# Attention phase: division of the softmax-weight scaling of the probability tiles between GpSimd and ScalarE, with its schedule entries and semaphores

A Trainium2 kernel in raw Bass, reviewed for correctness before it was run.

## The reference

~~~python
import jax
import jax.numpy as jnp
from jax import lax
import numpy as np
D_MODEL = 1024
BATCH = 1
SEQ = 2048
DEPTH = 1
DEC_BATCH = 8
DEC_SEQ = 8
PAST_LEN = 2048
PAGE_SIZE = 128
HEAD_DIM = 64
A_HEADS = 6
A_WIDTH = A_HEADS * HEAD_DIM
DILATED = ((128, 1), (512, 4), (2048, 16))
MAX_WINDOW = 2048
BAND_BLOCK = 128
LRU_BLOCKS = 6
LRU_BLOCK_DIM = 64
LRU_WIDTH = LRU_BLOCKS * LRU_BLOCK_DIM
CONV_W = 4
LRU_C = 8.0
C_HEADS = 6
C_KDIM = 128
C_VDIM = 64
C_KWIDTH = C_HEADS * C_KDIM
C_VWIDTH = C_HEADS * C_VDIM
C_CHUNK = 64
MIX_WIDTH = A_WIDTH + LRU_WIDTH + C_VWIDTH
SPLIT_SIZES = (A_WIDTH, A_WIDTH, A_WIDTH, A_WIDTH, LRU_WIDTH, LRU_WIDTH, C_KWIDTH, C_KWIDTH, C_VWIDTH, C_VWIDTH)
IN_WIDTH = sum(SPLIT_SIZES)
RMS_EPS = 1e-6
kernel_name = 'hybrid_dilated_rglru_hgrn2_step'
def rmsnorm(x, g):
    xf = x.astype(jnp.float32)
    y = xf * lax.rsqrt(jnp.mean(xf * xf, axis=-1, keepdims=True) + RMS_EPS)
    return (y * g.astype(jnp.float32)).astype(x.dtype)
def split_columns(z):
    parts, start = [], 0
    for size in SPLIT_SIZES:
        parts.append(z[..., start:start + size])
        start += size
    return parts
def dilated_branch_prompt(q, k, v, window, dilation):
    b, s, h, dh = q.shape
    n_back = window // dilation
    m = s // dilation
    nb = -(-m // BAND_BLOCK)
    mp = nb * BAND_BLOCK
    def to_blocks(t):
        t = t.reshape(b, m, dilation, h, dh).transpose(0, 2, 1, 3, 4)
        t = jnp.pad(t, ((0, 0), (0, 0), (0, mp - m), (0, 0), (0, 0)))
        return t.reshape(b, dilation, nb, BAND_BLOCK, h, dh)
    def band(t):
        prev = jnp.pad(t, ((0, 0), (0, 0), (1, 0), (0, 0), (0, 0), (0, 0)))[:, :, :-1]
        return jnp.concatenate([prev, t], axis=3)
    qb = to_blocks(q)
    kband = band(to_blocks(k))
    vband = band(to_blocks(v))
    scores = jnp.einsum('brnqhd,brnkhd->brnhqk', qb, kband,
                        preferred_element_type=jnp.float32) * (dh ** -0.5)
    qi = jnp.arange(BAND_BLOCK)[:, None]
    ki = jnp.arange(2 * BAND_BLOCK)[None, :]
    dist = BAND_BLOCK + qi - ki
    blk = jnp.arange(nb)[:, None, None]
    valid = (dist >= 0) & (dist <= n_back) & ((blk > 0) | (ki >= BAND_BLOCK))
    scores = jnp.where(valid[:, None], scores, -jnp.inf)
    mx = jnp.max(scores, axis=-1, keepdims=True)
    p = jnp.exp(scores - mx)
    l = jnp.sum(p, axis=-1, keepdims=True)
    o = jnp.einsum('brnhqk,brnkhd->brnqhd', p, vband.astype(jnp.float32)) / jnp.swapaxes(l, 3, 4)
    lse = jnp.swapaxes((mx + jnp.log(l))[..., 0], 3, 4)
    def from_blocks(t):
        t = t.reshape(b, dilation, mp, *t.shape[4:])[:, :, :m]
        t = jnp.moveaxis(t, 1, 2)
        return t.reshape(b, s, *t.shape[3:])
    return from_blocks(o), from_blocks(lse)
def dilated_branch_sample(q, k_all, v_all, window, dilation, n_buf):
    t_len, dh = q.shape[1], q.shape[-1]
    n_back = window // dilation
    idx = n_buf + jnp.arange(t_len)[:, None] - dilation * jnp.arange(n_back + 1)[None, :]
    valid = idx >= 0
    idx = jnp.maximum(idx, 0)
    kg = jnp.take(k_all, idx, axis=1)
    vg = jnp.take(v_all, idx, axis=1)
    scores = jnp.einsum('bthd,btnhd->bthn', q, kg, preferred_element_type=jnp.float32) * (dh ** -0.5)
    scores = jnp.where(valid[:, None, :], scores, -jnp.inf)
    mx = jnp.max(scores, axis=-1, keepdims=True)
    p = jnp.exp(scores - mx)
    l = jnp.sum(p, axis=-1, keepdims=True)
    o = jnp.einsum('bthn,btnhd->bthd', p, vg.astype(jnp.float32)) / l
    return o, (mx + jnp.log(l))[..., 0]
def combine_by_denominator(branches):
    outs = jnp.stack([o for o, _ in branches], axis=0)
    lses = jnp.stack([l for _, l in branches], axis=0)
    wts = jax.nn.softmax(lses, axis=0)
    return jnp.sum(wts[..., None] * outs, axis=0)
def causal_conv(x_pad, conv_w, conv_b):
    s = x_pad.shape[1] - (CONV_W - 1)
    out = conv_b
    for j in range(CONV_W):
        out = out + x_pad[:, j:j + s] * conv_w[j]
    return out
def rg_lru(xc, h0, w_a, b_a, w_x, b_x, lam):
    bsz, s, _ = xc.shape
    xb = xc.reshape(bsz, s, LRU_BLOCKS, LRU_BLOCK_DIM)
    r = jax.nn.sigmoid(jnp.einsum('bshi,hij->bshj', xb, w_a).reshape(bsz, s, LRU_WIDTH).astype(jnp.float32)
                       + b_a.astype(jnp.float32))
    i = jax.nn.sigmoid(jnp.einsum('bshi,hij->bshj', xb, w_x).reshape(bsz, s, LRU_WIDTH).astype(jnp.float32)
                       + b_x.astype(jnp.float32))
    log_a = -LRU_C * r * jax.nn.softplus(-lam.astype(jnp.float32))
    a = jnp.exp(log_a)
    u = jnp.sqrt(-jnp.expm1(2.0 * log_a)) * (i * xc.astype(jnp.float32))
    def combine(e1, e2):
        a1, b1 = e1
        a2, b2 = e2
        return a1 * a2, a2 * b1 + b2
    a_cum, u_cum = lax.associative_scan(combine, (a, u), axis=1)
    h = a_cum * h0.astype(jnp.float32)[:, None] + u_cum
    return h, h[:, -1]
def hgrn2(q, k, v, logf, s0):
    bsz, s = q.shape[:2]
    L = min(C_CHUNK, s)
    nc = -(-s // L)
    pad = nc * L - s
    def chunks(t):
        t = jnp.pad(t, ((0, 0), (0, pad), (0, 0), (0, 0)))
        return t.reshape(bsz, nc, L, *t.shape[2:]).transpose(1, 0, 3, 2, 4)
    qc, kc, vc, fc = chunks(q), chunks(k), chunks(v), chunks(logf)
    causal = jnp.tril(jnp.ones((L, L), dtype=bool))
    def step(state, inp):
        qt, kt, vt, ft = inp
        bcum = jnp.cumsum(ft, axis=2)
        o_inter = jnp.einsum('bhld,bhdv->bhlv', qt * jnp.exp(bcum), state)
        diff = bcum[:, :, :, None, :] - bcum[:, :, None, :, :]
        decay = jnp.exp(jnp.where(causal[:, :, None], diff, -jnp.inf))
        attn = jnp.einsum('bhtd,bhtsd,bhsd->bhts', qt, decay, kt)
        o = o_inter + jnp.einsum('bhts,bhsv->bhtv', attn, vt)
        blast = bcum[:, :, -1:]
        new_state = (jnp.exp(blast[:, :, 0])[..., None] * state
                     + jnp.einsum('bhsd,bhsv->bhdv', kt * jnp.exp(blast - bcum), vt))
        return new_state, o
    s_fin, o = lax.scan(step, s0.astype(jnp.float32), (qc, kc, vc, fc))
    o = o.transpose(1, 0, 3, 2, 4).reshape(bsz, nc * L, C_HEADS, C_VDIM)[:, :s]
    return o, s_fin
def hybrid_layer(x, kv_buf, conv_buf, h0, s0, lb, norm_g, w_in, conv_w, conv_b,
                 w_a, b_a, w_x, b_x, lam, c_norm_g, w_out):
    bsz, s, _ = x.shape
    h = rmsnorm(x, norm_g)
    z = h @ w_in
    qa, ka, va, ga, xb, gb, qc, fc, ic, gc = split_columns(z)
    qa = qa.reshape(bsz, s, A_HEADS, HEAD_DIM)
    ka = ka.reshape(bsz, s, A_HEADS, HEAD_DIM)
    va = va.reshape(bsz, s, A_HEADS, HEAD_DIM)
    if kv_buf is None:
        branches = [dilated_branch_prompt(qa, ka, va, w, r) for (w, r) in DILATED]
        keep = min(MAX_WINDOW, s)
        k_state, v_state = ka[:, s - keep:], va[:, s - keep:]
    else:
        k_buf, v_buf = kv_buf
        n_buf = k_buf.shape[1]
        k_all = jnp.concatenate([k_buf.astype(ka.dtype), ka], axis=1)
        v_all = jnp.concatenate([v_buf.astype(va.dtype), va], axis=1)
        branches = [dilated_branch_sample(qa, k_all, v_all, w, r, n_buf) for (w, r) in DILATED]
        k_state, v_state = ka, va
    o_a = combine_by_denominator(branches).reshape(bsz, s, A_WIDTH) * jax.nn.silu(ga.astype(jnp.float32))
    x_pad = jnp.concatenate([conv_buf.astype(xb.dtype), xb], axis=1)
    xc = causal_conv(x_pad, conv_w, conv_b)
    hb, h_last = rg_lru(xc, h0, w_a, b_a, w_x, b_x, lam)
    o_b = hb * jax.nn.silu(gb.astype(jnp.float32))
    conv_state = x_pad[:, -(CONV_W - 1):]
    q = jax.nn.silu(qc.astype(jnp.float32)).reshape(bsz, s, C_HEADS, C_KDIM) * (C_KDIM ** -0.5)
    lbh = lb.reshape(C_HEADS, C_KDIM)
    g = lbh + (1.0 - lbh) * jax.nn.sigmoid(fc.astype(jnp.float32)).reshape(bsz, s, C_HEADS, C_KDIM)
    v = ic.astype(jnp.float32).reshape(bsz, s, C_HEADS, C_VDIM)
    oc, s_fin = hgrn2(q, 1.0 - g, v, jnp.log(g), s0)
    oc = oc * lax.rsqrt(jnp.mean(oc * oc, axis=-1, keepdims=True) + RMS_EPS)
    oc = (oc * c_norm_g.astype(jnp.float32).reshape(C_HEADS, C_VDIM)).reshape(bsz, s, C_VWIDTH)
    o_c = oc * jax.nn.silu(gc.astype(jnp.float32))
    mixed = jnp.concatenate([o_a, o_b, o_c], axis=-1).astype(x.dtype)
    y = x + mixed @ w_out
    return y, (k_state, v_state, conv_state, h_last, s_fin)
def setup_inputs(seed: int = 0) -> dict:
    key = jax.random.key(seed)
    ks = jax.random.split(key, 20)
    f32 = jnp.float32
    w_buf = min(MAX_WINDOW, PAST_LEN)
    nrm = lambda k, shape: jax.random.normal(k, shape, dtype=f32)
    return {
        'x_prompt': nrm(ks[0], (BATCH, SEQ, D_MODEL)),
        'x_sample': nrm(ks[1], (DEC_BATCH, DEC_SEQ, D_MODEL)),
        'cache_k_win': nrm(ks[2], (DEPTH, DEC_BATCH, w_buf, A_HEADS, HEAD_DIM)),
        'cache_v_win': nrm(ks[3], (DEPTH, DEC_BATCH, w_buf, A_HEADS, HEAD_DIM)),
        'state_conv': 0.5 * nrm(ks[4], (DEPTH, DEC_BATCH, CONV_W - 1, LRU_WIDTH)),
        'state_lru': 0.5 * nrm(ks[5], (DEPTH, DEC_BATCH, LRU_WIDTH)),
        'state_hgrn': 0.3 * nrm(ks[6], (DEPTH, DEC_BATCH, C_HEADS, C_KDIM, C_VDIM)),
        'norm_g': 1.0 + 0.02 * nrm(ks[7], (DEPTH, D_MODEL)),
        'w_in': nrm(ks[8], (DEPTH, D_MODEL, IN_WIDTH)) * D_MODEL ** -0.5,
        'conv_w': nrm(ks[9], (DEPTH, CONV_W, LRU_WIDTH)) * CONV_W ** -0.5,
        'conv_b': 0.01 * nrm(ks[10], (DEPTH, LRU_WIDTH)),
        'lru_w_a': nrm(ks[11], (DEPTH, LRU_BLOCKS, LRU_BLOCK_DIM, LRU_BLOCK_DIM)) * LRU_BLOCK_DIM ** -0.5,
        'lru_b_a': 0.01 * nrm(ks[12], (DEPTH, LRU_WIDTH)),
        'lru_w_x': nrm(ks[13], (DEPTH, LRU_BLOCKS, LRU_BLOCK_DIM, LRU_BLOCK_DIM)) * LRU_BLOCK_DIM ** -0.5,
        'lru_b_x': 0.01 * nrm(ks[14], (DEPTH, LRU_WIDTH)),
        'lru_lambda': jax.random.uniform(ks[15], (DEPTH, LRU_WIDTH), dtype=f32, minval=4.3, maxval=9.0),
        'hgrn_lb_logits': 0.1 * nrm(ks[16], (DEPTH, C_KWIDTH)),
        'hgrn_norm_g': 1.0 + 0.02 * nrm(ks[17], (DEPTH, C_VWIDTH)),
        'w_out': nrm(ks[18], (DEPTH, MIX_WIDTH, D_MODEL)) * MIX_WIDTH ** -0.5,
        'final_norm_g': 1.0 + 0.02 * nrm(ks[19], (D_MODEL,)),
    }
def reference(x_prompt, x_sample, cache_k_win, cache_v_win, state_conv, state_lru, state_hgrn,
              norm_g, w_in, conv_w, conv_b, lru_w_a, lru_b_a, lru_w_x, lru_b_x, lru_lambda,
              hgrn_lb_logits, hgrn_norm_g, w_out, final_norm_g):
    lb_w = jax.nn.softmax(hgrn_lb_logits.astype(jnp.float32), axis=0)
    lb_all = jnp.cumsum(lb_w, axis=0) - lb_w[0]
    bp = x_prompt.shape[0]
    xp, xs = x_prompt, x_sample
    sp, ss = [], []
    for l in range(DEPTH):
        lw = (norm_g[l], w_in[l], conv_w[l], conv_b[l], lru_w_a[l], lru_b_a[l], lru_w_x[l], lru_b_x[l],
              lru_lambda[l], hgrn_norm_g[l], w_out[l])
        xp, st_p = hybrid_layer(
            xp, None,
            jnp.zeros((bp, CONV_W - 1, LRU_WIDTH), dtype=xp.dtype),
            jnp.zeros((bp, LRU_WIDTH), dtype=jnp.float32),
            jnp.zeros((bp, C_HEADS, C_KDIM, C_VDIM), dtype=jnp.float32),
            lb_all[l], *lw)
        xs, st_s = hybrid_layer(
            xs, (cache_k_win[l], cache_v_win[l]), state_conv[l], state_lru[l], state_hgrn[l],
            lb_all[l], *lw)
        sp.append(st_p)
        ss.append(st_s)
    y_prompt = rmsnorm(xp, final_norm_g)
    y_sample = rmsnorm(xs, final_norm_g)
    k_win_prompt = jnp.stack([t[0] for t in sp])
    v_win_prompt = jnp.stack([t[1] for t in sp])
    k_win_sample = jnp.stack([t[0] for t in ss])
    v_win_sample = jnp.stack([t[1] for t in ss])
    conv_prompt = jnp.stack([t[2] for t in sp])
    conv_sample = jnp.stack([t[2] for t in ss])
    lru_prompt = jnp.stack([t[3] for t in sp])
    lru_sample = jnp.stack([t[3] for t in ss])
    hgrn_prompt = jnp.stack([t[4] for t in sp])
    hgrn_sample = jnp.stack([t[4] for t in ss])
    return (y_prompt, y_sample, k_win_prompt, v_win_prompt, k_win_sample, v_win_sample,
            conv_prompt, conv_sample, lru_prompt, lru_sample, hgrn_prompt, hgrn_sample)
_drawn_inputs = setup_inputs
def setup_inputs(seed=0):
    import zlib
    import numpy as np
    out = dict(_drawn_inputs(seed))
    spreads = {}
    factors = {'state_hgrn': 4.867,
     'lru_b_a': 21.791,
     'lru_b_x': 23.594,
     'hgrn_norm_g': 25.771,
     'final_norm_g': 8.0,
     'cache_k_win': 6.073,
     'cache_v_win': 4.733}
    for name, (base, spread) in spreads.items():
        noise = np.random.default_rng([zlib.crc32(name.encode()), seed]).standard_normal(out[name].shape)
        drawn = base * np.exp(spread * noise) if base else spread * noise
        out[name] = jnp.asarray(drawn.astype(out[name].dtype))
    for name, factor in factors.items():
        out[name] = (out[name] * factor).astype(out[name].dtype)
    return out
~~~

## The kernel before

This version passed the check below.

Parts that the change does not touch are left out, as marked.

~~~python
from contextlib import ExitStack, contextmanager
import itertools
import numpy as np
import concourse.bass as bass
from concourse import mybir
F32 = mybir.dt.float32
F32R = mybir.dt.float32r
I32 = mybir.dt.int32
ALU = mybir.AluOpType
ACT = mybir.ActivationFunctionType
AX_X = mybir.AxisListType.X
P = 128
D = 1024
KD = D // P
SEQ = 2048
NB, NT = 8, 8
NS = NB * NT
T = SEQ + NS
NTILE = SEQ // P
EPS = 1e-6
HD = 64
NH = 6
AW = NH * HD
WIN = 2048
IN_W = 4608
NF = 21
ZQ, ZK, ZGA, ZQC, ZFC = 0, 3, 6, 9, 15
TK, TV, TIC, TGC = 0, AW, 2 * AW, 3 * AW
TCOLS = 4 * AW
NEG = -1.0e30
BASE = 0
DILATED = ((128, 1), (512, 4), (2048, 16))
SCALE = HD ** -0.5
NC = DILATED[1][1]
# ... lines 35 to 60 left out
ROOM, ROOM_END = 17664, 229376
# ... lines 62 to 69 left out
FG = ((0, 512), (512, 384), (896, 384), (1280, 384), (1664, 448))
NFG = len(FG)
FW = FG[0][1]
TAIL = SEQ - FG[-1][0]
ZCH = [(kind, c) for kind in "qa" for c in range(3)]
FORDER = ([(kind, c) for c in range(3) for kind in "xg"] + [("k", c) for c in range(3)]
          + [s for h in range(NH) for s in (("f", h), ("c", h), ZCH[h])])
CK, CT = FORDER.index(("k", 0)), FORDER.index(("f", 0))
NFC = len(FORDER)
FCOL = {"q": 0, "k": 384, "a": 1152, "x": 1536, "g": 1920, "c": 2304, "f": 3072}
SKH, SKL, SQH, SQL = 0, AW, 2 * AW, 3 * AW
ZROW = {"q": ZQ, "k": ZK, "a": ZGA, "c": ZQC, "f": ZFC}
TGRP = ((3840, TIC), (4224, TGC), (768, TV))
TTILES = [(j * P, P) for j in range(NTILE)] + [(SEQ, NS)]
XTILES = len(TTILES)
NLRU = 3 * NFG
NHG = NH * NFG
HALVES = (64, 32, 16, 8, 4, 2, 1)
NL = len(HALVES)
NM = NL - 1
BURST = 3
NLEV = 4
HPLAN = {0: [("hu", 2), ("hpb", 2), ("htb", 2), ("hv", 2), ("hc1", 1), ("h1", 1), ("hm0", 1)],
# ... lines 93 to 97 left out
QUAD = 32
LOG_EXP = "natural_log_exp_and_others"
# ... lines 100 to 223 left out
def front(nc, sem, io, con, zf, zt, zs, mab, mt):
    NC3 = AW // P
    XPAD = 3 + SEQ
    PROWS, OROWS = NB * 3 + NB + 4 + 4, NB * 3 + 3 + 1 + NB
# ... lines 228 to 231 left out
    with ExitStack() as ctx:
# ... lines 233 to 240 left out
        NR = 2
# ... lines 242 to 251 left out
        NX, NN = 5, 3
# ... lines 253 to 272 left out
        RING = 9
# ... lines 274 to 281 left out
        bank = [ctx.enter_context(nc.psum_tensor(f"f_bank{b}", [P, 512], F32)) for b in range(3)]
        tps = [ctx.enter_context(nc.psum_tensor(f"f_tps{b}", [P, 512], F32)) for b in range(4)]
        op = ctx.enter_context(nc.psum_tensor("f_op", [P, 512], F32))
# ... lines 285 to 301 left out
        S = {n: sem("f_" + n) for n in names}
# ... lines 303 to 307 left out
        RT = 5
        FIRST_X = 4
# ... lines 310 to 313 left out
        KPACK = [(m * 4, min(m * 4 + 4, XTILES)) for m in range((XTILES + 3) // 4)]
        NKP = len(KPACK)
        TFIRST = (0, CK, None)
# ... lines 317 to 525 left out
        def _(pool):
            G = nc.gpsimd
# ... lines 528 to 603 left out
        def _(act):
            A = nc.scalar.activation
# ... lines 606 to 816 left out
        def _(dve):
            V = nc.vector
# ... lines 819 to 1300 left out
CLS = SEQ // NC
SB = CLS // P
QR = P // NC
LEAD = 11
def class_masks(V, link, near_d, far_d, low, cnt, near, far):
    (w1, _), (w2, r2), (w3, r3) = DILATED
    link(V.tensor_scalar(near, near_d, 0.0, NEG, ALU.is_lt, ALU.mult))
# ... lines 1308 to 1350 left out
KM = 3 * AW // P
LANES = ((0, 3), (1, 2))
LANE, STEP = (0, 1, 1, 0), (0, 0, 1, 1)
SCALES = [(0, 0, 0), (0, 0, 1), (0, 0, 2), (0, 1, 0), (1, 0, 0), (1, 1, 0), (0, 3, 0), (0, 2, 0), (1, 3, 0), (1, 2, 0)]
# ... lines 1355 to 1362 left out
def attend_schedule():
# ... lines 1364 to 1393 left out
    for u in range(len(units)):
# ... lines 1395 to 1401 left out
                assert not halves
                order += [("ve", 0), ("qa", 2), ("qa", 3)]
        if h == 1:
            order += later.get(k, [])
        if h and h + 1 < NH:
            order += {2: [("lk", h + 1)], 12: [("qn", 2 * h + 2)], 18: [("lv", 1)] * (h == 1), 22: [("qn", 2 * h + 3)]}.get(k, [])
        merged, spread = (2, 5) if h == 1 else (1, 4)
        if h and k in (merged, spread):
            order.append(("x" if k == merged else "z", h - 1))
        if k + 1 == per:
            order.append(("w", h))
        done = u + 1 - per - LEAD
        while done >= 0 and made < done // per * gper + done % per * gper // per + 1:
            turn()
    left = (NH - 1) * gper - made
    for n in range(left):
        turn()
        if n in (1, 3):
            order.append(("x" if n == 1 else "z", NH - 1))
    order.append(("pl", 0))
    for n in itertools.count():
        if 4 <= n < 4 + KM:
            order.append(("pw", n - 4))
        if n == 11:
            order.append(("pm", 0))
        if n == 16:
            order.append(("pt", 0))
        if made == len(groups):
            break
# ... lines 1431 to 1433 left out
def attend_project(nc, sem, io, con, zf, zt, zs, mt, mab):
    units, groups, ends, order = attend_schedule()
    PER = len(units) // NH
    NCH = NH // 2
    NEAR = 512
    FAR = WIN - NEAR
    (_, _), (_, _), (w3, r3) = DILATED
    MM = P // NT
    FJ = FAR // r3 // MM
    NJ = NEAR // P
    NFAR = FJ * MM
    NW = NEAR + NT
    NK = NW + NFAR
    KT = FJ + NJ
    R, USED = 3 * QR, 2 * QR + 2 * NT
    OR = 3 * P // NC
    WR = 4
    W = NH * NS
    LV = [l for l in range(NL) if 2 * HALVES[l] <= NT]
    with ExitStack() as ctx:
        def sb(name, shape, dt=F32):
            return ctx.enter_context(nc.sbuf_tensor("a_" + name, shape, dt))
        def ps(name, words=512):
            return ctx.enter_context(nc.psum_tensor("a_" + name, [P, words], F32))
# ... lines 1458 to 1477 left out
        khi, klo = ([keys.tile(n + "0", [P, SEQ], F32R), keys1.tile(n + "1", [P, SEQ], F32R)] for n in ("khi", "klo"))
        qst = [keys.tile(f"qst{p}", [P, SEQ], F32R) for p in range(2)]
        qn = [c.tile(f"qn{p}", [P, SEQ], F32R) for p, c in enumerate((keys, scaled))]
        pfs, pna, pnb = [], [], []
        for p, c in enumerate((probs0, probs1)):
            f0, f1 = c.tile(f"pf{p}0", [P, NC, P]), c.tile(f"pf{p}1", [P, NC, 2 * P])
            pna.append(c.tile(f"pna{p}", [P, 2, 2 * P]))
            f3 = c.tile(f"pf{p}3", [P, NC, 4 * P])
            pnb.append(c.tile(f"pnb{p}", [P, NTILE - 2, 2 * P]))
            pfs.append([f0, f1, c.tile(f"pf{p}2", [P, NC, 3 * P]), f3])
        vn, vf = ([c.tile(f"{n}{p}", [P, NTILE, P]) for p, c in enumerate((vals0, vals1))] for n in ("vn", "vf"))
        pt = [turned.tile(f"pt{r}", [P, 4 * P]) for r in range(4)]
        gs = [gates0.tile("gs0", [P, SEQ]), gates1.tile("gs1", [P, SEQ])]
        oa = [outs.tile(f"oa{p}", [P, CLS]) for p in range(2)]
        fmask, nmask = masks.tile("fmask", [P, CLS]), masks.tile("nmask", [P, 2 * P])
        pcol, pcf = rest.tile("pcol", [P, 2], I32), rest.tile("pcf", [P, 3])
        sn, sf = [rest.tile(f"sn{p}", [P, 2, NTILE]) for p in range(2)], [rest.tile(f"sf{p}", [P, NC, 2, SB]) for p in range(2)]
        quarter, unit_row = rest.tile("quarter", [P, NC]), rest.tile("unit_row", [P, QR])
        exch = rest.tile("exch", [P, NC * NC * 2 * SB])
        mix = rest.tile("mix", [P, 6, NC, SB])
        wt = [rest.tile(f"wt{p}", [P, 2, NTILE]) for p in range(2)]
        bank_s, bank_t, bank_x, bank_o = [ps(f"s{b}") for b in range(3)], [ps(f"t{b}") for b in range(2)], ps("x"), ps("o", 1024)
        sp_, tp, xp, op = bank_s, bank_t, bank_x, [bank_o[:, b * 512:(b + 1) * 512] for b in range(2)]
        k_in = [sem(f"a_k_in{p}") for p in range(2)]
        q_in = [sem(f"a_q_in{p}") for p in range(2)]
        v_in = [sem(f"a_v_in{p}") for p in range(2)]
        g_in = [sem(f"a_g_in{p}") for p in range(2)]
        store = [sem(f"a_store{p}") for p in range(2)]
        S = {n: sem("a_" + n) for n in ("iota", "mask", "q_first", "q_near", "scores", "shifted", "exped", "own",
                                        "masks", "far_out", "far_in", "back_out", "back_in", "apart", "expw", "weights", "scaled", "turned", "copied_a", "copied_v", "used", "final",
                                        "held")}
        cls = lambda t: t.rearrange("p (g i) -> p g i", g=NC)
        natural = lambda t: t.rearrange("p (i g) -> p g i", g=NC)
        members = lambda t: t.rearrange("p (i a) -> p a i", a=NC)
        quad = lambda a: slice(a * QR, (a + 1) * QR)
        def width(u):
            h, i, far, m = units[u]
            return P * (i + 1) if far else (P if i == m == 0 else 2 * P)
        def near_block(h, j):
# ... lines 1517 to 1525 left out
                return sf[h % 2][:, m, k, i:i + 1]
            return sn[h % 2][:, k, NC * i + m:NC * i + m + 1]
        def prob_block(h, block):
            i, far, m, j = block
            if far:
                return pfs[h % 2][i][:, m, j * P:(j + 1) * P]
            own = NC * i + m
            c = P * (j - max(own - 1, 0))
            return near_block(h, own)[:, c:c + P]
        def scaled_by(h, i, far, m):
            part = min(m, 2) if (far, i) == (0, 0) else 0
            return len(SCALES) * h + SCALES.index((far, i, part)) + 1
        owner = ["v" if t % 4 == 3 else "a" for t in range(len(groups))]
        def copied(eng, t):
            mine = owner[t]
            eng.wait_ge(S["copied_" + mine], BASE + owner[:t + 1].count(mine))
        def evacuate(eng, t, mine):
            if owner[t] != mine:
                return
            w = len(groups[t][1]) * P
            eng.wait_ge(S["turned"], BASE + t + 1)
            if t >= 4:
                eng.wait_ge(S["used"], BASE + t - 3)
            if mine == "a":
                nc.scalar.activation(pt[t % 4][:, :w], tp[t % 2][:, :w], ACT.Copy).then_inc(S["copied_a"], 1)
            else:
                nc.vector.tensor_copy(pt[t % 4][:, :w], tp[t % 2][:, :w]).then_inc(S["copied_v"], 1)
        ints_at = Place(FREE + 6144, 2048).tile("ints", [P, SEQ])
        stage = [early.tile(f"stage{r}", [P, AW]) for r in range(2)]
        h_kk, h_qc, h_kd, h_bb, h_lk, h_qd, h_cut, h_sq = (early.tile("h_" + n, [P, W]) for n in ("kk", "qc", "kd", "bb", "lk", "qd", "cut", "sq"))
        h_fc, h_qr, h_gg = h_kd, h_qd, h_lk
        h_attn, h_sqo = early.tile("h_attn", [NS, NH, NS]), early.tile("h_sqo", [NS, AW])
        h_mask = [early.tile(f"h_mask{l}", [NS, NS]) for l in LV]
        h_qdb = [early.tile(f"h_qdb{p}", [P, NB * (NS + NT)]) for p in range(2)]
        h_s, h_gc, h_vv = late.tile("h_s", [P, NB, AW]), late.tile("h_gc", [NS, AW]), late.tile("h_vv", [NS, AW])
        h_kdt, h_gl, h_small = late.tile("h_kdt", [NS, NH * P]), late.tile("h_gl", [P, NB * NH]), late.tile("h_small", [NS, 3, NH])
        h_rowm = late.tile("h_rowm", [NS, NB])
        lev_at = late.used
        h_lev = [late.tile(f"h_lev{l}", [P, W]) for l in LV]
        late.used = lev_at
        h_vb = [late.tile(f"h_vb{p}", [NS, NB, HD]) for p in range(2)]
        h_lbl, h_tiny, h_op = con["lbl"], con["tiny"], bank_x
        v_bank = [bank_o[:, b * 512:(b + 1) * 512] for b in range(2)]
        VS = {x: sem("v_" + x) for x in ("sum", "out")}
        v_store = [sem(f"v_store{r}") for r in range(2)]
        NV = XTILES - J0
        H = {x: sem("h_" + x) for x in ("windows", "f_in", "q_in", "v_in", "s_in", "const", "sig", "gated",
# ... lines 1573 to 1609 left out
        whi = keys.tile("whi", [P, KM, D], F32R)
        wlo = [(keys if k < 1 else keys1 if k < 5 else probs0).tile(f"wlo{k}", [P, D], F32R) for k in range(KM)]
        wraw = [probs0.tile(f"wraw{k}", [P, D]) for k in range(WR)]
        mm_ = [c.tile(f"m{p}", [P, AW]) for p, c in enumerate((gatez, probs1))]
        mbt, mhi = ([c.tile(f"{n}{p}", shape, dt) for p, c in enumerate((gates1, probs1))]
                    for n, shape, dt in (("mb", [P, 6, P], F32), ("mhi", [P, KM, P], F32R)))
        mf, mlo_b = ([c.tile(f"{n}{p}", [P, 3, P], dt) for p, c in enumerate((rest, probs1))] for n, dt in (("mf", F32), ("mlo_b", F32R)))
        mlo_a = [c.tile(f"mlo_a{p}", [P, 6, P], F32R) for p, c in enumerate((probs0, probs1))]
        kk, vv, qbd = vals1.tile("k", [P, KT, AW]), probs1.tile("v", [P, KT + 1, AW]), probs1.tile("qbd", [P, NB, R])
        kt = vals0.tile("kt", [P, 3, NEAR])
        qs, ks, ga, ot = (vals0.tile(n, [P, 3, NS]) for n in ("qs", "ks", "ga", "ot"))
        ptt, sfar = vals0.tile("ptt", [P, KT + 1, NH * NT]), vals0.tile("sfar", [P, FJ * NH])
        far_rows, orow = vals0.tile("far_rows", [P, FJ * 3, QR]), vals0.tile("orow", [OR, P])
        qtok, qrep = gates0.tile("qtok", [NS, AW]), gates0.tile("qrep", [P, AW])
        prob, smask = gates0.tile("prob", [R, NK]), gates0.tile("smask", [R, NK])
        sel8, selm = gates0.tile("sel8", [P, NT]), gates0.tile("selm", [P, MM])
        yy, xx = [turned.tile(f"y{p}", [P, D]) for p in range(2)], [scaled.tile(f"x{p}", [P, D]) for p in range(2)]
        gfin, pfar = outs.tile("gfin", [P, D]), masks.tile("pfar", [R, NFAR, NT])
        small = [rest.tile(f"small{p}", [P, 4]) for p in range(2)]
        tcol, tf, sums = rest.tile("tcol", [R, 2], I32), rest.tile("tf", [R, 1]), rest.tile("sums", [R, 4])
# ... lines 1630 to 1634 left out
        Z = {n: sem("p_" + n) for n in ("par_in", "g_in", "k_in", "v_in", "made", "ready", "masked", "q_turned",
# ... lines 1636 to 1639 left out
        KLOADS, VLOADS = 16 * (FJ + 1), 16 * (FJ + 2)
# ... lines 1641 to 1667 left out
        def all_scored(eng):
            eng.wait_ge(S["scores"], BASE + len(units))
        def all_shifted(eng):
            eng.wait_ge(S["shifted"], BASE + len(units))
        def turned_of(eng, h):
            eng.wait_ge(S["turned"], BASE + ends[2 * h + 1] + 1)
        def used_of(eng, h):
            eng.wait_ge(S["used"], BASE + ends[2 * h + 1] + 1)
        def final_of(eng, h):
            eng.wait_ge(S["final"], BASE + 2 * (h + 1))
        def stored(eng, n):
            eng.wait_ge(store[n % 2], BASE + 32 * (n // 2 + 1))
# ... lines 1680 to 1685 left out
        def _(sp):
            def load_split(h):
                p, rows = h % 2, lambda part: zs[part + h * HD:part + (h + 1) * HD, :]
                for d, part in enumerate((SQH, SQL)):
                    sp.dma_start(qst[p][d * HD:(d + 1) * HD, :].bitcast(F32), rows(part)).then_inc(q_in[p], 16)
                for dst, part in ((khi[p], SKH), (klo[p], SKL)):
                    for d in range(2):
                        sp.dma_start(dst[d * HD:(d + 1) * HD, :].bitcast(F32), rows(part)).then_inc(k_in[p], 16)
            def load_v(c):
                cols = slice(TV + c * P, TV + (c + 1) * P)
# ... lines 1696 to 1744 left out
            for kind, n in order:
# ... lines 1746 to 1777 left out
                elif kind == "f":
                    h, step = n // 2, n % 2
                    sp.wait_ge(S["final"], BASE + n + 1)
                    for lane, both in enumerate(LANES):
                        i = both[step]
# ... lines 1783 to 1811 left out
                elif kind == "pp" and n == 0:
                    used_of(sp, NH - 1)
                    for dst, z in ((qs, ZQ), (ks, ZK), (ga, ZGA)):
                        sp.dma_start(dst[:], zf[z * P:(z + 3) * P, SEQ:T].rearrange("(c p) t -> p c t", p=P)).then_inc(Z["par_in"], 16)
                    load_cached(0)
                    for b in range(2):
# ... lines 1818 to 1835 left out
                elif kind == "ph":
                    sp.wait_ge(Z["final"], BASE + n + 1)
                    y = io["y_prompt"][n * P:(n + 1) * P, :] if n < NTILE else io["y_sample"]
                    sp.dma_start(y, yy[n % 2][:rows_of(n), :]).then_inc(y_out[n % 2], 16)
# ... lines 1840 to 1846 left out
        def _(pool):
            G = nc.gpsimd
# ... lines 1849 to 1872 left out
            for kind, n in order:
# ... lines 1874 to 1892 left out
                elif kind == "hv":
                    if n == 0:
                        pool.wait_ge(H["pairs"], BASE + 1 + len(LV))
                        pool.wait_ge(H["v_in"], BASE + 32)
                        pool.wait_ge(H["const"], BASE + hgrn_const)
# ... lines 1898 to 1901 left out
                elif kind == "hr":
                    pool.wait_ge(H["stat"], BASE + 2)
                    G.tensor_tensor(h_small[:, 2, :], h_small[:, 1, :], con["mhalf"][:NS, 0:1].to_broadcast([NS, NH]),
                                    ALU.pow).then_inc(H["scaled"], 1)
                elif kind == "t":
                    h = groups[n][0]
                    if n and groups[n - 1][0] == h:
                        continue
                    pool.wait_ge(S["back_out"], BASE + h + 1)
                    for far, i, part in SCALES:
                        if far:
                            pool.wait_ge(S["weights"], BASE + h + 1)
                            p, m0 = pfs[h % 2][i][:], 0
                        elif i == 0:
                            p, m0 = ((pna[h % 2][:, 0:1, 0:P], 0), (pna[h % 2][:, 1:2, :], 1), (pnb[h % 2][:, 0:2, :], 2))[part]
                        else:
                            p, m0 = pnb[h % 2][:, NC * i - 2:NC * (i + 1) - 2, :], 0
                        _, ms, w = p.shape
                        by_row = wt[h % 2][:, far, :].rearrange("p (m i) -> p m i", i=SB)[:, m0:m0 + ms, i]
                        G.tensor_tensor(p, p, by_row.unsqueeze(2).to_broadcast([P, ms, w]), ALU.mult).then_inc(S["scaled"], 1)
                elif kind == "si":
                    turned_of(pool, NH - 1)
                    used_of(pool, NH - 1)
# ... lines 1925 to 1942 left out
        def _(act):
            A = nc.scalar.activation
            def near_keys(b, pr):
                act.wait_ge(Z["k_turned"], BASE + 3 * b + pr + 1)
                if b:
                    act.wait_ge(Z["near"], BASE + b)
                else:
                    act.wait_ge(Z["masked"], BASE + masked_all)
                A(kt[:, pr, :], bank(f"K{pr}", b)[:], ACT.Copy).then_inc(Z["kt_a"], 1)
            for kind, n in order:
                if kind == "qa":
# ... lines 1954 to 1957 left out
                    tiles, src = near_queries(n)
                    A(tiles, src, ACT.Copy).then_inc(S["q_first"], 1)
                elif kind == "ha":
                    act.wait_ge(H["f_in"], BASE + 16)
                    A(h_gg[:], h_fc[:], ACT.Sigmoid).then_inc(H["sig"], 1)
                    A(h_kk[:], h_fc[:], ACT.Sigmoid, scale=-1.0).then_inc(H["sig"], 1)
                    act.wait_ge(H["q_in"], BASE + 16)
                    A(h_sq[:], h_qr[:], ACT.Sigmoid).then_inc(H["sig"], 1)
                elif kind == "vb":
                    j, rows = n, TTILES[n][1]
                    act.wait_ge(VS["sum"], BASE + j - J0 + 1)
                    if j >= J0 + 2:
                        act.wait_ge(v_store[j % 2], BASE + 16 * ((j - J0) // 2))
                    A(stage[j % 2][:rows, :], v_bank[j % 2][:rows, 0:AW], ACT.Copy).then_inc(VS["out"], 1)
                elif kind == "hc":
                    act.wait_ge(H["sig"], BASE + 1)
                    for h in range(NH):
                        ins = A(heads(h_bb)[:, h, :], heads(h_gg)[:, h, :], ACT.Ln, bias=h_lbl[:, 3, h:h + 1], scale=h_lbl[:, 1, h:h + 1])
                    ins.then_inc(H["log_g"], 1)
                    act.wait_ge(H["gated"], BASE + 1)
                    act.wait_ge(H["log_g"], BASE + 1)
# ... lines 1979 to 1987 left out
                elif kind == "hz":
                    for part, (h0, h1) in enumerate(((0, 4), (4, NH))):
                        act.wait_ge(H["kd_turned"], BASE + part + 1)
                        A(h_kdt[:, h0 * P:h1 * P], bank_h("K", part)[:NS, 0:(h1 - h0) * P], ACT.Copy).then_inc(H["kd_copied"], 1)
                elif kind == "hq":
                    act.wait_ge(H["o_sum"], BASE + NH)
                    A(h_sqo[:], h_op[:NS, 0:AW], ACT.Square).then_inc(H["squared"], 1)
                elif kind == "u":
                    act.wait_ge(S["shifted"], BASE + n + 1)
                    A(probs(n), probs(n), ACT.Exp, bias=stat(n, 0), scale=-1.0, accum_out=stat(n, 1)).then_inc(S["exped"], 1)
                elif kind == "x":
                    act.wait_ge(S["apart"], BASE + n + 1)
                    A(mix[:, 1:3, :, :], mix[:, 1:3, :, :], ACT.Exp).then_inc(S["expw"], 1)
                elif kind == "t":
                    if n == 0:
                        tile_out(act, XTILES - 1)
                    evacuate(act, n, "a")
                elif kind == "pw":
                    act.wait_ge(w_in[n % WR], BASE + 16 * (n // WR + 1))
                    all_scored(act)
                    A(whi[:, n, :], wraw[n % WR][:], ACT.Copy).then_inc(Z["w_hi"], 1)
                elif kind == "pt":
                    act.wait_ge(Z["turned"], BASE + n + 1)
                    if n >= 2:
                        act.wait_ge(Z["lo"], BASE + n - 1)
                    w = rows_of(n)
                    A(mf[n % 2][:, :, :w], mp[:, 0:AW].rearrange("p (k t) -> p k t", t=P)[:, :, :w], ACT.Copy).then_inc(Z["copied"], 1)
                elif kind == "sq":
                    act.wait_ge(Z["par_in"], BASE + 48)
                    act.wait_ge(Z["q_turned"], BASE + 1)
                    final_of(act, NH - 1)
                    A(qtok[:], bank("T", 0)[:NS, 0:AW], ACT.Copy).then_inc(Z["q_tok"], 1)
                elif kind == "sk":
                    near_keys(n, 0)
                    near_keys(n, 2)
                elif kind == "sx":
                    act.wait_ge(Z["shifted"], BASE + n + 1)
                    A(prob[:], prob[:], ACT.Exp, bias=sums[:, 0:1], scale=-1.0, accum_out=sums[:, 1:2]).then_inc(Z["exped"], 1)
                elif kind == "sm":
                    act.wait_ge(Z["p_near_t"], BASE + n + 1)
                    src = bank("N", n)
                    A(by_pair(ptt[:, FJ:KT, :]), own_columns(src[:, 0:NJ * R]), ACT.Copy).then_inc(Z["p_near"], 1)
                    A(by_pair(ptt[:NT, KT:KT + 1, :]), own_columns(src[:NT, NJ * R:(NJ + 1) * R]), ACT.Copy).then_inc(Z["p_near"], 1)
                elif kind == "pf":
                    act.wait_ge(Z["resid"], BASE + 2 * n + 2)
# ... lines 2033 to 2035 left out
        def _(dve):
            V = nc.vector
# ... lines 2038 to 2048 left out
            ch.link(V.reduce_sum(unit_row[:], con["ident"][:].rearrange("p (a u) -> p u a", a=NC), AX_X))
            V.memset(exch[:], 0.0).then_inc(S["masks"], 1)
            own = Chain(dve, S["own"])
            def spread(src, x):
# ... lines 2053 to 2055 left out
            def far_stats(h):
                dve.wait_ge(S["exped"], BASE + PER * (h + 1))
                if h == 0:
                    dve.wait_ge(S["masks"], BASE + 1)
                else:
                    dve.wait_ge(S["back_in"], BASE + h)
                spread(sf[h % 2][:].rearrange("p g k i -> p g (k i)"), 2 * SB).then_inc(S["far_out"], 1)
            def merge(h):
                p = h % 2
                nm, nl = members(sn[p][:, 0, :]), members(sn[p][:, 1, :])
                fm, fl = (xp[:, 0:NC * 2 * SB].rearrange("p (a k i) -> p k a i", a=NC, k=2)[:, k] for k in range(2))
                dve.wait_ge(S["far_in"], BASE + h + 1)
                own.link(V.tensor_tensor(mix[:, 0], nm, fm, ALU.min))
                own.mark(V.tensor_tensor(mix[:, 1], mix[:, 0], nm, ALU.subtract))
                V.tensor_tensor(mix[:, 2], mix[:, 0], fm, ALU.subtract).then_inc(S["apart"], 1)
                dve.wait_ge(S["expw"], BASE + h + 1)
                own.mark(V.tensor_tensor(mix[:, 3], nl, mix[:, 1], ALU.mult))
                own.link(V.tensor_tensor(mix[:, 4], fl, mix[:, 2], ALU.mult))
                own.link(V.tensor_tensor(mix[:, 3], mix[:, 3], mix[:, 4], ALU.add))
                own.link(V.reciprocal(mix[:, 5], mix[:, 3]))
                if h >= 2:
                    dve.wait_ge(S["scaled"], BASE + len(SCALES) * (h - 1))
                own.mark(V.tensor_tensor(wt[p][:, 0, :].rearrange("p (a i) -> p a i", a=NC), mix[:, 1], mix[:, 5], ALU.mult))
                own.link(V.tensor_tensor(mix[:, 4], mix[:, 2], mix[:, 5], ALU.mult))
                spread(mix[:, 4], SB).then_inc(S["back_out"], 1)
            ready, masked = Chain(dve, Z["ready"]), Chain(dve, Z["masked"])
            ident = con["ident"]
            def take(j):
                dve.wait_ge(H["pairs"], BASE + j + 1)
                if j:
                    dve.wait_ge(H["taken"], BASE + j)
# ... lines 2087 to 2090 left out
            def split_mixed(i):
# ... lines 2092 to 2105 left out
                for k, (src, a, b, low) in enumerate(parts):
                    dve.wait_ge(Z["hi"], BASE + 2 * i + k + 1)
                    ins = V.tensor_tensor(low[:, :, :n], src, mhi[p][:, a:b, :n], ALU.subtract)
                ins.then_inc(Z["lo"], 1)
            for kind, n in order:
                if kind == "u":
# ... lines 2112 to 2114 left out
                    if h >= 2:
                        dve.wait_ge(S["turned"], BASE + last_group(groups, h - 2, i) + 1)
                    probs_free(dve, n)
                    mask = fmask[:, CLS - w:] if far else nmask[:, 2 * P - w:]
                    hold(dve, S["held"])
                    V.tensor_tensor_reduce(out=probs(n), in0=sp_[n % 3][:, :w], in1=mask, scale=-SCALE, scalar=1.0e30,
                                           op0=ALU.add, op1=ALU.min, accum_out=stat(n, 0)).then_inc(S["shifted"], 1)
                elif kind == "hb":
                    dve.wait_ge(H["sig"], BASE + 2)
# ... lines 2124 to 2152 left out
                elif kind == "hu":
# ... lines 2154 to 2157 left out
                    for b in range(NB):
                        s, u = h_s[:, b, hv(n)], bank_h("U", n)[:, b * HD:(b + 1) * HD]
                        ins = V.scalar_tensor_tensor(out=s, in0=s, scalar=h_gl[:, b * NH + n:b * NH + n + 1], in1=u,
                                                     op0=ALU.mult, op1=ALU.add)
                    ins.then_inc(H["s_new"], 1)
                elif kind == "hq":
                    dve.wait_ge(H["squared"], BASE + 1)
# ... lines 2165 to 2167 left out
                elif kind == "hn":
                    dve.wait_ge(H["scaled"], BASE + 1)
                    V.tensor_tensor(v3(h_sqo[:]), v3(h_op[:NS, 0:AW]), h_small[:, 2, :].unsqueeze(2).to_broadcast([NS, NH, HD]),
                                    ALU.mult).then_inc(H["normed"], 1)
# ... lines 2172 to 2178 left out
                elif kind == "z":
                    dve.wait_ge(S["back_in"], BASE + n + 1)
                    V.tensor_copy(wt[n % 2][:, 1, :], xp[:, 64:64 + NTILE]).then_inc(S["weights"], 1)
                elif kind == "t":
                    evacuate(dve, n, "v")
                elif kind == "f":
                    h, step = n // 2, n % 2
                    g0 = (2 * (h % 2) + step) * CLS
                    dve.wait_ge(S["used"], BASE + ends[n] + 1)
                    dve.wait_ge(g_in[h // 2 % 2], BASE + 64 * (h // 4 + 1))
                    if n >= 2:
                        dve.wait_ge(store[n % 2], BASE + 32 * (n // 2))
                    V.tensor_tensor(natural(oa[n % 2][:]), cls(op[n % 2]),
                                    natural(gs[h // 2 % 2][:, g0:g0 + CLS]), ALU.mult).then_inc(S["final"], 1)
                elif kind == "pw":
                    dve.wait_ge(Z["w_hi"], BASE + n + 1)
# ... lines 2195 to 2220 left out
                elif kind == "ss":
# ... lines 2222 to 2228 left out
                    V.tensor_tensor(far_rows[:, :, 0:2 * NT].rearrange("p x (a t) -> p x a t", t=NT),
                                    sfar[:].rearrange("p (x a) -> p x a", a=2).unsqueeze(3).to_broadcast([P, FJ * 3, 2, NT]),
                                    sel8[:].unsqueeze(1).unsqueeze(1).to_broadcast([P, FJ * 3, 2, NT]), ALU.mult).then_inc(Z["apart"], 1)
                elif kind == "sk":
                    dve.wait_ge(Z["k_turned"], BASE + 3 * n + 2)
# ... lines 2234 to 2286 left out
                elif kind == "ph":
# ... lines 2288 to 2291 left out
                    V.scalar_tensor_tensor(out=yy[p][:w, :], in0=yy[p][:w, :], scalar=small[p][:w, 2:3], in1=gfin[:w, :],
                                           op0=ALU.mult, op1=ALU.mult).then_inc(Z["final"], 1)
        @block.tensor
        def _(pe):
# ... lines 2296 to 2301 left out
            def score(b, pr):
                rows = slice(pr * QR, (pr + 1) * QR)
                mm = nc.tensor.matmul(scr[rows, 0:NEAR], qbd[:, b, rows], kt[:, pr, :], start=True, stop=True)
                if pr == 2:
                    mm.then_inc(Z["near"], 1)
            def new_scores(b):
                for pr in range(3):
                    rows = slice(pr * QR, (pr + 1) * QR)
                    nc.tensor.matmul(scr[rows, NEAR:NW], qbd[:, b, rows], ks[:, pr, b * NT:(b + 1) * NT], start=True, stop=True)
            def far_scores(b):
                pe.wait_ge(Z["apart"], BASE + b + 1)
                for j in range(FJ):
                    mm = nc.tensor.matmul(scr[:R, NW + j * MM:NW + (j + 1) * MM],
# ... lines 2315 to 2321 left out
            for kind, n in order:
# ... lines 2323 to 2360 left out
                elif kind == "ho":
                    if n == 0:
                        pe.wait_ge(H["taken"], BASE + 1 + len(LV))
                        pe.wait_ge(H["v_in"], BASE + 32)
                        pe.wait_ge(H["s_in"], BASE + 16)
# ... lines 2366 to 2387 left out
                elif kind == "x":
                    if n == 0:
                        pe.wait_ge(H["out"], BASE + 1)
                    pe.wait_ge(S["far_out"], BASE + n + 1)
                    for c in range(NC):
                        mm = nc.tensor.matmul(xp[quad(c), 0:NC * 2 * SB], unit_row[:], exch[:, c * NC * 2 * SB:(c + 1) * NC * 2 * SB],
                                              start=True, stop=True)
                    mm.then_inc(S["far_in"], 1)
                elif kind == "z":
                    pe.wait_ge(S["back_out"], BASE + n + 1)
                    if n:
                        pe.wait_ge(S["weights"], BASE + n)
                    for c in range(NC):
                        mm = nc.tensor.matmul(xp[quad(c), 64:64 + NC * SB], unit_row[:], exch[:, c * NC * SB:(c + 1) * NC * SB],
                                              start=True, stop=True)
                    mm.then_inc(S["back_in"], 1)
                elif kind == "t":
                    h, blocks = groups[n]
                    pe.wait_ge(S["scaled"], BASE + max(scaled_by(h, i, far, m) for i, far, m, _ in blocks))
                    if n >= 2:
                        copied(pe, n - 2)
                    elif n == 0:
                        hgrn_over(pe)
                    for c, blk in enumerate(blocks):
                        mm = nc.tensor.transpose(tp[n % 2][:, c * P:(c + 1) * P], prob_block(h, blk), ident[:])
                    mm.then_inc(S["turned"], 1)
                elif kind == "o":
                    h, blocks = groups[n]
# ... lines 2416 to 2422 left out
                    if begun and max(begun) >= 2:
                        pe.wait_ge(S["final"], BASE + max(begun) - 1)
                    copied(pe, n)
                    for c, blk in enumerate(blocks):
# ... lines 2427 to 2434 left out
                        mm = nc.tensor.matmul(out, val, pt[n % 4][:, c * P:(c + 1) * P], start=blk == first_block(i),
                                              stop=blk == (i, 1, NC - 1, i))
                    mm.then_inc(S["used"], 1)
                elif kind == "sk":
                    pe.wait_ge(Z["k_in"], BASE + KLOADS * (n + 1))
# ... lines 2440 to 2466 left out
                elif kind == "so":
# ... lines 2468 to 2472 left out
                    else:
                        pe.wait_ge(S["weights"], BASE + NH)
                    for j in range(KT + 1):
                        w = P if j < KT else NT
# ... lines 2477 to 2484 left out
                elif kind == "pt":
# ... lines 2486 to 2491 left out
                    for k in range(3):
                        mm = nc.tensor.transpose(mp[:, k * P:k * P + w], mm_[n % 2][:w, k * P:(k + 1) * P], ident[:w, :w])
                    mm.then_inc(Z["turned"], 1)
                elif kind == "sq":
                    pe.wait_ge(Z["par_in"], BASE + 48)
# ... lines 2497 to 2515 left out
def semaphores(nc):
    before = nc.snapshot_sems()
    yield lambda name: nc.alloc_semaphore(name=name)
    nc.clear_and_free_semaphores(nc.allocated_since(before))
    nc.all_engine_barrier()
def build(nc, io, upto=99):
    with ExitStack() as ctx:
        scratch = lambda n, sh: io[n] if n in io else nc.dram_tensor(n, sh, F32, kind=io.get("scratch", "Internal")).ap()
# ... lines 2524 to 2528 left out
        con = {
            "ident": ctx.enter_context(nc.sbuf_tensor("c_ident", [P, P], F32)),
            "one": ctx.enter_context(nc.sbuf_tensor("c_one", [P, P], F32)),
            "mhalf": ctx.enter_context(nc.sbuf_tensor("c_mhalf", [P, 2], F32)),
# ... lines 2533 to 2535 left out
        con["lbl"] = ctx.enter_context(nc.sbuf_tensor("c_lbl", [P, 4, NH], F32))
# ... lines 2537 to 2547 left out
_INS = {
# ... lines 2549 to 2556 left out
_OUTS = [
# ... lines 2558 to 2564 left out
def kernel(**inputs):
# ... lines 2566 to 2571 left out
    for name, (own, shape) in _INS.items():
# ... lines 2573 to 2576 left out
        io[own] = nc.dram_tensor(f"in_{own}", a.shape, _mybir.dt.from_np(a.dtype), kind="ExternalInput").ap()
    for own, shape, _ in _OUTS:
        io[own] = nc.dram_tensor(f"out_{own}", shape, _mybir.dt.float32, kind="ExternalOutput").ap()
# ... lines 2580 to 2583 left out
~~~

## The change

The far-band probabilities of each head used to be multiplied by their merge weights on GpSimd, in the same run as the near-band ones. The change gives the far tiles to ScalarE as `Copy` activations with a per-partition scale, placed in the shared schedule as `zf` entries soon after the weights return. GpSimd keeps the six near scalings and no longer waits for the returned far weights. A second semaphore, `far_scaled`, lets the transposes and the reuse of the weight tile wait for each kind separately.

~~~diff
--- before.py
+++ after.py
@@ -1407,8 +1407,10 @@
             order += {2: [("lk", h + 1)], 12: [("qn", 2 * h + 2)], 18: [("lv", 1)] * (h == 1), 22: [("qn", 2 * h + 3)]}.get(k, [])
         merged, spread = (2, 5) if h == 1 else (1, 4)
         if h and k in (merged, spread):
             order.append(("x" if k == merged else "z", h - 1))
+        if h and k in (5, 6, 7, 9):
+            order.append(("zf", 4 * (h - 1) + (5, 6, 7, 9).index(k)))
         if k + 1 == per:
             order.append(("w", h))
         done = u + 1 - per - LEAD
         while done >= 0 and made < done // per * gper + done % per * gper // per + 1:
@@ -1417,8 +1419,9 @@
     for n in range(left):
         turn()
         if n in (1, 3):
             order.append(("x" if n == 1 else "z", NH - 1))
+        order.extend(("zf", 4 * (NH - 1) + x) for x in {3: (0,), 4: (1,), 5: (2, 3)}.get(n, ()))
     order.append(("pl", 0))
     for n in itertools.count():
         if 4 <= n < 4 + KM:
             order.append(("pw", n - 4))
@@ -1503,9 +1506,9 @@
         v_in = [sem(f"a_v_in{p}") for p in range(2)]
         g_in = [sem(f"a_g_in{p}") for p in range(2)]
         store = [sem(f"a_store{p}") for p in range(2)]
         S = {n: sem("a_" + n) for n in ("iota", "mask", "q_first", "q_near", "scores", "shifted", "exped", "own",
-                                        "masks", "far_out", "far_in", "back_out", "back_in", "apart", "expw", "weights", "scaled", "turned", "copied_a", "copied_v", "used", "final",
+                                        "masks", "far_out", "far_in", "back_out", "back_in", "apart", "expw", "weights", "scaled", "far_scaled", "turned", "copied_a", "copied_v", "used", "final",
                                         "held")}
         cls = lambda t: t.rearrange("p (g i) -> p g i", g=NC)
         natural = lambda t: t.rearrange("p (i g) -> p g i", g=NC)
         members = lambda t: t.rearrange("p (i a) -> p a i", a=NC)
@@ -1531,11 +1534,16 @@
                 return pfs[h % 2][i][:, m, j * P:(j + 1) * P]
             own = NC * i + m
             c = P * (j - max(own - 1, 0))
             return near_block(h, own)[:, c:c + P]
-        def scaled_by(h, i, far, m):
-            part = min(m, 2) if (far, i) == (0, 0) else 0
-            return len(SCALES) * h + SCALES.index((far, i, part)) + 1
+        NEARS, FARS = [s for s in SCALES if not s[0]], [s for s in SCALES if s[0]]
+        def scaled_blocks(eng, h, blocks):
+            scales = [(far, i, min(m, 2) if (far, i) == (0, 0) else 0) for i, far, m, _ in blocks]
+            near, far = [s for s in scales if not s[0]], [s for s in scales if s[0]]
+            if near:
+                eng.wait_ge(S["scaled"], BASE + len(NEARS) * h + max(NEARS.index(s) for s in near) + 1)
+            if far:
+                eng.wait_ge(S["far_scaled"], BASE + len(FARS) * h + max(FARS.index(s) for s in far) + 1)
         owner = ["v" if t % 4 == 3 else "a" for t in range(len(groups))]
         def copied(eng, t):
             mine = owner[t]
             eng.wait_ge(S["copied_" + mine], BASE + owner[:t + 1].count(mine))
@@ -1907,13 +1915,10 @@
                     h = groups[n][0]
                     if n and groups[n - 1][0] == h:
                         continue
                     pool.wait_ge(S["back_out"], BASE + h + 1)
-                    for far, i, part in SCALES:
-                        if far:
-                            pool.wait_ge(S["weights"], BASE + h + 1)
-                            p, m0 = pfs[h % 2][i][:], 0
-                        elif i == 0:
+                    for far, i, part in NEARS:
+                        if i == 0:
                             p, m0 = ((pna[h % 2][:, 0:1, 0:P], 0), (pna[h % 2][:, 1:2, :], 1), (pnb[h % 2][:, 0:2, :], 2))[part]
                         else:
                             p, m0 = pnb[h % 2][:, NC * i - 2:NC * (i + 1) - 2, :], 0
                         _, ms, w = p.shape
@@ -1997,8 +2002,15 @@
                     A(probs(n), probs(n), ACT.Exp, bias=stat(n, 0), scale=-1.0, accum_out=stat(n, 1)).then_inc(S["exped"], 1)
                 elif kind == "x":
                     act.wait_ge(S["apart"], BASE + n + 1)
                     A(mix[:, 1:3, :, :], mix[:, 1:3, :, :], ACT.Exp).then_inc(S["expw"], 1)
+                elif kind == "zf":
+                    h, i = n // len(FARS), FARS[n % len(FARS)][1]
+                    act.wait_ge(S["weights"], BASE + h + 1)
+                    for m in range(NC):
+                        p = pfs[h % 2][i][:, m, :]
+                        ins = A(p, p, ACT.Copy, scale=wt[h % 2][:, 1, m * SB + i:m * SB + i + 1])
+                    ins.then_inc(S["far_scaled"], 1)
                 elif kind == "t":
                     if n == 0:
                         tile_out(act, XTILES - 1)
                     evacuate(act, n, "a")
@@ -2073,9 +2085,10 @@
                 own.link(V.tensor_tensor(mix[:, 4], fl, mix[:, 2], ALU.mult))
                 own.link(V.tensor_tensor(mix[:, 3], mix[:, 3], mix[:, 4], ALU.add))
                 own.link(V.reciprocal(mix[:, 5], mix[:, 3]))
                 if h >= 2:
-                    dve.wait_ge(S["scaled"], BASE + len(SCALES) * (h - 1))
+                    dve.wait_ge(S["scaled"], BASE + len(NEARS) * (h - 1))
+                    dve.wait_ge(S["far_scaled"], BASE + len(FARS) * (h - 1))
                 own.mark(V.tensor_tensor(wt[p][:, 0, :].rearrange("p (a i) -> p a i", a=NC), mix[:, 1], mix[:, 5], ALU.mult))
                 own.link(V.tensor_tensor(mix[:, 4], mix[:, 2], mix[:, 5], ALU.mult))
                 spread(mix[:, 4], SB).then_inc(S["back_out"], 1)
             ready, masked = Chain(dve, Z["ready"]), Chain(dve, Z["masked"])
@@ -2402,9 +2415,9 @@
                                               start=True, stop=True)
                     mm.then_inc(S["back_in"], 1)
                 elif kind == "t":
                     h, blocks = groups[n]
-                    pe.wait_ge(S["scaled"], BASE + max(scaled_by(h, i, far, m) for i, far, m, _ in blocks))
+                    scaled_blocks(pe, h, blocks)
                     if n >= 2:
                         copied(pe, n - 2)
                     elif n == 0:
                         hgrn_over(pe)
~~~

## The check

The check is the build for the chip, then a run in the instruction-level simulator with its race detector on. The run must end, and the outputs must be finite and agree with the reference within bounds. The ways it can end:

A. it passes
B. a data race: two accesses to the same memory (SBUF, PSUM or DRAM) that nothing orders, a PSUM bank conflict among them
C. a semaphore race: a wait that different increments can meet, or an increment or clear that is not ordered with a wait and can change what the wait sees
D. deadlock or hang: instructions wait on each other for ever, whether the build finds the cycle, the simulator stops, or the run times out
E. NaN or inf turns up in an output or on the way
F. wrong values: finite, but they differ from the reference by more than the check allows
G. a read of memory that was never written or still holds another tile's data, or an access out of bounds
H. the build refuses the kernel: no space, an operand or instruction that the hardware rules do not allow, or a check of the builder such as low-precision accumulation
I. the chip stops the program with an error

## The review, before the run

**Schedule and deadlock.** This is the riskiest part, because every engine walks one `order` list. It is safe if each wait points to an earlier entry, or to one within the same entry, with no cycle of waits inside that entry.
- `zf` waits on `S["weights"]` at `h + 1`, which DVE raises in entry `z` of that head.
- For loop head 1, `z` comes at k=5 and is appended just before `zf` 0. For later heads, `z` comes at k=4.
- The other `zf` entries come at k=6, 7 and 9.
- A head has 32 units (4 values of `i`, 4 of `m`, near and far). With `LEAD = 11`, the first transpose of head h-1 needs u+1-32-11 = 32(h-1), so it falls at k=10 of head h. All four `zf` entries precede it.

**Tail.** The last `zf` pair is emitted only if `left` is at least 6.
- The blocks per head are 40 far and 31 near, 71 in all. At most four fit a group (`pt` is `[P, 4 * P]`), so `gper` is at least 18.
- At u=191, `done` = 149, so `made` = 4·18 + 21·18//32 + 1 = 84 and `left` = 90 - 84 = 6.
- The trips are n=0..5, so n=5 exists. `gper` of 19 or 20 also gives 6, and larger values do not give less.
- `z` is appended before `zf` 20 at n=3, and head 5's transposes start after this loop.

This is the place that deserves the least trust, because the margin is zero and the grouping code is not shown.

**Counts.** `NEARS` has 6 entries and `FARS` has 4, in the order i = 0, 1, 3, 2.
- GpSimd raises `scaled` 6 times per head, 36 in all. ScalarE raises `far_scaled` once per `zf`, 24 in all.
- `scaled_blocks` waits for 6h or 4h plus the largest index plus one, separately for near and far. It keeps the old `min(m, 2)` rule for the near i=0 parts.
- `merge(h)` waits for 6(h-1) and 4(h-1), which is exactly heads 0 to h-2. The `zf` entries for head h-2 lie in head h-1, far earlier.
- Each semaphore has a single raising engine, so no wait can be met by a foreign increment. The visible waits on `S["scaled"]` are all converted.

**Far tiles `pfs`.** ScalarE writes them with `Exp` and now writes them again with `Copy`.
- The chain between the two is `exped` (all PER units), `far_stats`, `far_out`, `far_in`, `merge`, `back_out`, `back_in`, `weights`. This orders ScalarE's re-read of its own output, so it does not rest on program order alone.
- PE reads after `far_scaled`. DVE overwrites two heads later, after `S["turned"]`.
- Only the last of the four `Copy` instructions increments. ScalarE is a strict FIFO, and the existing `log_g` code uses the same pattern.

**Weight tile `wt`.** DVE writes row 1 in `z` and increments `weights`; ScalarE then reads it. The next write to that buffer follows the new `far_scaled` wait in `merge`, on the same engine. GpSimd reads row 0 after `back_out`, so it no longer needs `weights`.

**Later reuse of the probability regions.** The visible users of these regions, such as `si`, wait through `turned_of`. The transposes of a head together wait for all six near and all four far scalings, so `turned` still implies that every scaling is finished.

**Indices and shapes.** The old row view was `(m i)` with `i=SB`, so its column is m·4+i, equal to `m * SB + i`. `pfs[..][i][:, m, :]` is `[P, (i+1)*128]`, at most 512 columns. The scale is `[P, 1]` float32, like the pointer scale already used for `Ln`. `FARS[...][1]` is `i`.

**Operand rules and numerics.** The Trainium skill's page "ScalarE: Activation LUTs" allows scale as a per-partition pointer operand and says that copy appears in every table set. In-place use matches the existing `Exp`. The product is still one float32 multiply, and nothing is read unwritten. No PSUM access is added. One extra semaphore is unlikely to exceed those available.

Remaining doubt is in hidden lines: the grouping, the helper `turn`, and the builder's handling of `Copy` with a pointer scale.

Chances: A 91%, B 3%, C 1%, D 2%, E 0.5%, F 1%, G 0.5%, H 0.8%, I 0.2%.

Forecast: A.

## The result

The version passed the check. It also gave the right result on a Trainium2 chip.

## An earlier try

An earlier version of this change deadlocked:

~~~text
DeadlockException: Deadlock detected!
simulate(): machine quiescent with 16 timeline(s) still parked — deadlock:
  core 0 I-16952: parked on SemWait { wait: SyncWait { sync_type: semaphore, id: 132, ant_name: Some("a_final"), wait_mode: sem_ge_imm, wait_value: Some(6), wait_reg: None }, receive_overhead_ns: 0 }
  core 0 I-17358: parked on SemWait { wait: SyncWait { sync_type: semaphore, id: 121, ant_name: Some("a_back_out"), wait_mode: sem_ge_imm, wait_value: Some(4), wait_reg: None }, receive_overhead_ns: 35 }
  core 0 I-17359: parked on DeviceAcquire { device: Engine { engine: Pool, component: WAIT_STAGE }, role: OTHER, parts: DeviceParts { mask: 65535, mode: 0 } }
  core 0 I-17360: parked on DeviceAcquire { device: Engine { engine: Pool, component: WAIT_STAGE }, role: OTHER, parts: DeviceParts { mask: 65535, mode: 0 } }
  core 0 I-17361: parked on DeviceAcquire { device: Engine { engine: Pool, component: WAIT_STAGE }, role: OTHER, parts: DeviceParts { mask: 65535, mode: 0 } }
  core 0 I-17362: parked on DeviceAcquire { device: Engine { engine: Pool, component: WAIT_STAGE }, role: OTHER, parts: DeviceParts { mask: 65535, mode: 0 } }
[cut]
~~~

From that version to this one:

~~~diff
--- before.py
+++ after.py
@@ -2080,19 +2080,20 @@
                 own.link(V.tensor_tensor(mix[:, 0], nm, fm, ALU.min))
                 own.mark(V.tensor_tensor(mix[:, 1], mix[:, 0], nm, ALU.subtract))
                 V.tensor_tensor(mix[:, 2], mix[:, 0], fm, ALU.subtract).then_inc(S["apart"], 1)
                 dve.wait_ge(S["expw"], BASE + h + 1)
                 own.mark(V.tensor_tensor(mix[:, 3], nl, mix[:, 1], ALU.mult))
                 own.link(V.tensor_tensor(mix[:, 4], fl, mix[:, 2], ALU.mult))
                 own.link(V.tensor_tensor(mix[:, 3], mix[:, 3], mix[:, 4], ALU.add))
                 own.link(V.reciprocal(mix[:, 5], mix[:, 3]))
                 if h >= 2:
-                    dve.wait_ge(S["scaled"], BASE + len(SCALES) * (h - 1))
+                    dve.wait_ge(S["scaled"], BASE + len(NEARS) * (h - 1))
+                    dve.wait_ge(S["far_scaled"], BASE + len(FARS) * (h - 1))
                 own.mark(V.tensor_tensor(wt[p][:, 0, :].rearrange("p (a i) -> p a i", a=NC), mix[:, 1], mix[:, 5], ALU.mult))
                 own.link(V.tensor_tensor(mix[:, 4], mix[:, 2], mix[:, 5], ALU.mult))
                 spread(mix[:, 4], SB).then_inc(S["back_out"], 1)
             ready, masked = Chain(dve, Z["ready"]), Chain(dve, Z["masked"])
             ident = con["ident"]
             def take(j):
                 dve.wait_ge(H["pairs"], BASE + j + 1)
                 if j:
                     dve.wait_ge(H["taken"], BASE + j)
~~~

## Which parts matter

Each of these was run through the same check:

- the change without its part at lines 2001 to 2001 (from `elif kind == "t":`) of the kernel before: deadlocked ("DeadlockException: Deadlock detected! / simulate(): machine quiescent with 16 timeline(s) still parked — deadlock: /   core 0 I-16902: parked on SemWait { wait: SyncWait { sync_type: semaphore, id: 132, ant_name: Some("a_final"), wait_mode: sem_ge_imm, wait_value: Some(1), wait_reg: None }, receive_overhead_ns: 0 }")

## Why

**The wait in `merge` before the weight tile is reused.** This is the place where the earlier try deadlocked.
- `scaled` used to count ten scalings per head. After the split, GpSimd raises it only for `NEARS`, six per head.
- The earlier try kept `dve.wait_ge(S["scaled"], BASE + len(SCALES) * (h - 1))`. For `merge(2)` it asks for 10, and the passes for heads 0 and 1 give 12, so it is met, though late.
- For `merge(3)` it asks for 20, while three passes give 18. The missing two must come from GpSimd's pass for head 3.
- In code order, that pass begins with `pool.wait_ge(S["back_out"], BASE + h + 1)`, before any of its scalings. The fourth `back_out` is raised at the end of `merge(3)`, after the wait for 20.
- So VectorE waits for GpSimd's fourth pass, and that pass waits for VectorE's later increment.
- The log agrees: one timeline is parked on `a_back_out` with `wait_value: Some(4)`. The printed part of the log does not show VectorE's own wait, so that half is counted from the code.

This version waits for `len(NEARS) * (h - 1)` and `len(FARS) * (h - 1)`. For h = 3 these are 12 and 8, the totals of heads 0 and 1, which are finished by then. The diff between the two versions is only these lines.

**The producer of `far_scaled`.** ScalarE's `zf` branch is its only source. PE waits for it in `scaled_blocks`, and `merge` waits for it too. With the branch left out, the run deadlocked, with a wait for `a_final` at 1 parked. That fits transposes of head 0's far blocks that never start, so no `final` is ever raised.

**Position of the `zf` entries.** By the review's count, they stand at k = 5, 6, 7 and 9, and the first transpose of that head comes at k = 10. For the groups that ScalarE copies out, its `t` entry waits for `turned` in `evacuate`, and for a group with far blocks PE raises `turned` after its wait for `far_scaled`. If a `zf` stood behind such a `t` that needs it, ScalarE would wait for PE, and PE for ScalarE's later entry. Not run.

In the tail, the last two `zf` entries need trip n = 5, and the count gives exactly six trips. One trip fewer would have left head 5's `far_scaled` short by two. The pass shows that they were emitted.

**The far probabilities.** `act.wait_ge(S["weights"], BASE + h + 1)` ends a chain from `exped` through `far_out`, `far_in`, `back_out` and `back_in`. So the in-place `Copy` reads finished `Exp` results and finished weights. PE reads the tiles only after `far_scaled`. Dropping the wait on `weights` should expose a race; not run.

**Numbers.** Column `m * SB + i` is the same column as the old `(m i)` view with `i=SB`. Swapping the two strides would give finite wrong weights; not run. The Trainium skill's page "ScalarE: Activation LUTs" describes scale and bias as one fused multiply-add with a single rounding, so with no bias added the value that goes into the copy is one float32 product, as before.

**Not settled.** No run removes the `far_scaled` wait from `merge` alone. ScalarE's program order might cover part of what it protects. No run moves the `zf` entries either. The printed evidence does not show whether the kernel became faster.

## On a chip

A simulator pass leaves open whether ScalarE's `Copy` with a `[P, 1]` scale behaves on silicon as modelled, since the skill page on ScalarE says that a function missing from the active table set gives a wrong result without a fault, while copy is in every set. The stated chip run gave the right result, which closes this for that run. Nothing shown says how many chip runs there were.

## The review in hindsight

The forecast was right. The step that decided it was the count: "`merge(h)` waits for 6(h-1) and 4(h-1), which is exactly heads 0 to h-2", together with "The visible waits on `S["scaled"]` are all converted." The earlier try differed in exactly that wait and deadlocked.

The review gave its least trust to the schedule's tail, with its zero margin. No run shown varies the tail. The two runs that failed concern the consumer in `merge`, whose count the review checked in one bullet, and the producer in ScalarE's `zf` branch. It did not say what a stale `len(SCALES)` there would do, 20 asked against 18 available at h = 3. Its count that all four `zf` entries precede the head's first transpose holds, but it did not name ScalarE's own wait on `turned` as a reason why no `zf` may stand behind a ScalarE `t` entry that needs it.

## What to carry to other kernels

When a semaphore's increments are divided between two engines, search for every wait on the old name and recompute its number, including waits that guard buffer reuse far from the changed code. A stale count can be met on the first trip that uses it and fail on the next, as 10 against 12 and then 20 against 18, so compare the number asked with the number available on every trip. Check also that the new semaphore's producer exists and that its entries are in the schedule for every head; leaving out the producer's branch deadlocked the run.
